# A change to a kernel

A Trainium2 kernel in Tile for eight cores. Each change is traced through the code before it is run; then its result is given, and at the end why.

## The inputs

From the reference program:

~~~python
D_MODEL = 1024
BATCH = 1
SEQ = 512
DEPTH = 2
HEAD_DIM = 64
MIX_WIDTH = D_MODEL
FOURIER_WIDTH = MIX_WIDTH // 2
N_HEADS = (MIX_WIDTH - FOURIER_WIDTH) // HEAD_DIM
N_KV_HEADS = 2
KV_GROUP = N_HEADS // N_KV_HEADS
WINDOW = 128
BLOCK = 128
ROPE_THETA = 10000.0
D_FF = 2816
CONV_WIDTH = 3
EPS = 1e-6
Q_COLS = N_HEADS * HEAD_DIM
KV_COLS = N_KV_HEADS * HEAD_DIM
IN_COLS = FOURIER_WIDTH + Q_COLS + 2 * KV_COLS
kernel_name = "hybrid_fourier_swa_convffn_encoder"
_drawn_inputs = setup_float32
def setup_float32(seed: int = 0) -> dict:
    key = jax.random.key(0)
    ks = jax.random.split(key, 16)
    f32 = jnp.float32
    res_scale = (2.0 * DEPTH) ** -0.5
    def nrm(k, shape, scale):
        return jax.random.normal(k, shape, f32) * scale
    return {
        "x": nrm(ks[0], (BATCH, SEQ, D_MODEL), 1.0),
        "norm1": 1.0 + nrm(ks[1], (DEPTH, D_MODEL), 0.02),
        "w_in": nrm(ks[2], (DEPTH, D_MODEL, IN_COLS), D_MODEL ** -0.5),
        "w_fourier": nrm(ks[3], (DEPTH, FOURIER_WIDTH, FOURIER_WIDTH), FOURIER_WIDTH ** -0.5),
        "b_fourier": nrm(ks[4], (DEPTH, FOURIER_WIDTH), 0.02),
        "q_norm": 1.0 + nrm(ks[5], (DEPTH, HEAD_DIM), 0.02),
        "k_norm": 1.0 + nrm(ks[6], (DEPTH, HEAD_DIM), 0.02),
        "sink": nrm(ks[7], (DEPTH, N_HEADS), 0.5),
        "g_fourier_out": 1.0 + nrm(ks[8], (DEPTH, FOURIER_WIDTH), 0.02),
        "g_attn_out": 1.0 + nrm(ks[9], (DEPTH, Q_COLS), 0.02),
        "w_o": nrm(ks[10], (DEPTH, MIX_WIDTH, D_MODEL), MIX_WIDTH ** -0.5 * res_scale),
        "norm2": 1.0 + nrm(ks[11], (DEPTH, D_MODEL), 0.02),
        "w_up": nrm(ks[12], (DEPTH, D_MODEL, 2 * D_FF), D_MODEL ** -0.5),
        "conv_w": nrm(ks[13], (DEPTH, CONV_WIDTH, 2 * D_FF), CONV_WIDTH ** -0.5),
        "conv_b": nrm(ks[14], (DEPTH, 2 * D_FF), 0.02),
        "w_down": nrm(ks[15], (DEPTH, D_FF, D_MODEL), D_FF ** -0.5 * res_scale),
    }
def setup_float32(seed=0):
    import zlib
    import numpy as np
    out = dict(_drawn_inputs(seed))
    spreads = {}
    factors = {'norm1': 3.169,
     'b_fourier': 3.3,
     'q_norm': 6.724,
     'k_norm': 7.362,
     'sink': 8.0,
     'g_fourier_out': 6.714,
     'g_attn_out': 5.834,
     'norm2': 5.515,
     'conv_b': 5.217}
    for name, (base, spread) in spreads.items():
        noise = np.random.default_rng([zlib.crc32(name.encode()), seed]).standard_normal(out[name].shape)
        drawn = base * np.exp(spread * noise) if base else spread * noise
        out[name] = __import__('jax').numpy.asarray(drawn.astype(out[name].dtype))
    for name, factor in factors.items():
        out[name] = (out[name] * factor).astype(out[name].dtype)
    return out
def setup_inputs():
    return {k: jnp.asarray(v).astype(jnp.bfloat16) for k, v in setup_float32(0).items()}
~~~

## The kernel

This version passes the check below.

~~~python
import numpy as np
import ml_dtypes
import concourse.bass as bass
from concourse import mybir
BF = mybir.dt.bfloat16
HF = mybir.dt.float16
F32 = mybir.dt.float32
I32 = mybir.dt.int32
ACTF = mybir.ActivationFunctionType
ALU = mybir.AluOpType
ALL = ("core_a", "core_b", "hbm")
GROUPS = [list(range(8))]
NEG = -60000.0
def input_shard_spec():
    return {"w_down": (None, ALL, None)}
def _tok(r, f):
    return 32 * r + f if f < 32 else 256 + 32 * r + (f - 32)
def _consts():
    bf = ml_dtypes.bfloat16
    n = 512
    own = np.array([[_tok(r, f) for f in range(64)] for r in range(8)])
    gtok = np.array([[[_tok(r, 4 * p + g) for g in range(4)] for p in range(16)] for r in range(8)]).reshape(128, 4)
    idx = np.arange(n)
    ang = 2.0 * np.pi * ((idx[:, None] * idx[None, :]) % n) / n
    C = np.cos(ang) / np.sqrt(n)
    S = np.sin(ang) / np.sqrt(n)
    dft = np.stack([C, -S], 0).reshape(2, 4, 128, n).transpose(2, 0, 1, 3)
    seq = np.zeros((8, 128, 4, 2, 64), np.float32)
    for r in range(8):
        seq[r, :, :, 0, :] = C[gtok][:, :, own[r]]
        seq[r, :, :, 1, :] = S[gtok][:, :, own[r]]
    d = 64
    inv = 1.0 / (10000.0 ** (np.arange(0, d, 2, dtype=np.float32) / d))
    a = own[:, None, :].astype(np.float32) * inv[None, :, None]
    cos = np.cos(a)
    sin = np.sin(a)
    cos64 = np.concatenate([cos, cos], 1)
    sin64 = np.concatenate([-sin, sin], 1)
    rope = np.stack([np.concatenate([cos64, cos64], 1), np.concatenate([sin64, sin64], 1)], 2)
    natural = own.reshape(-1)
    maskT = np.where(np.abs(own[:, :, None] - natural[None, None, :]) <= 128, 0.0, NEG)
    perm = np.zeros((128, 128))
    for i in range(128):
        j = i + 32 if (i % 64) < 32 else i - 32
        perm[j, i] = 1.0
    blk = np.zeros((128, 128))
    blk[:64, :64] = 1.0 / 64
    blk[64:, 64:] = 1.0 / 64
    eye = np.eye(128)
    dup = np.zeros((128, 128))
    swp = np.zeros((128, 128))
    for i in range(128):
        dup[i % 64, i] = 1.0
        swp[(i % 64 + 32) % 64, i] = 1.0
    mats = np.stack([eye, perm, blk, dup, swp], 1)
    selw = np.zeros((128, 136), np.float32)
    bck = np.zeros((8, 4, 128), np.float32)
    for hh in range(2):
        selw[64 * hh:64 * hh + 64, 8 + hh] = 1.0 / 64
        for j in range(4):
            bck[2 * j + hh, j, 64 * hh:64 * hh + 64] = 1.0
    return {
        "dft": dft.reshape(128, -1).astype(bf),
        "seq": seq.reshape(8 * 128, 512).astype(bf),
        "rope": rope.reshape(8 * 128, 128).astype(np.float32),
        "maskT": maskT.reshape(8 * 64, 512).astype(np.float16),
        "mats": mats.reshape(128, -1).astype(bf),
        "selw": selw.astype(np.float16),
        "bck": bck.reshape(8, -1).astype(np.float16),
    }
def kernel(tc, ins, outs):
    nc = tc.nc
    K = {k: nc.inline_tensor(v, name="cst_" + k) for k, v in _consts().items()}
    out = outs[0]
    pid = nc.sync.partition_id()
    from contextlib import ExitStack
    with ExitStack() as st:
        cp = st.enter_context(tc.sbuf_pool(name="const", bufs=1))
        wp = st.enter_context(tc.sbuf_pool(name="wts", bufs=1))
        ap = st.enter_context(tc.sbuf_pool(name="act", bufs=1))
        tp = st.enter_context(tc.sbuf_pool(name="tmp", bufs=1))
        tq = st.enter_context(tc.sbuf_pool(name="tmp2", bufs=2))
        pools = {t: st.enter_context(tc.psum_pool(name="ps" + t, bufs=n)) for t, n in (("a", 2), ("t", 4), ("b", 1), ("s", 1))}
        def ct(shape, dt, name):
            return cp.tile(shape, dt, name=name)
        dma = nc.sync.dma_start
        mats = ct([128, 5, 128], BF, "mats")
        nc.scalar.dma_start(out=mats[:].rearrange("p a b -> p (a b)"), in_=K["mats"][:, :])
        eye, perm, blk64, dupm, swpm = [mats[:, i, :] for i in range(5)]
        cmat = ct([128, 4, 128], BF, "cmat")
        one1k, one512, one1, epsm = [cmat[:, i, :] for i in range(4)]
        hi = float(ml_dtypes.bfloat16(1e-6))
        for ap_, v in ((one1k, 1.0 / 1024), (epsm, 0.0), (epsm[0:1], hi), (epsm[32:33], 1e-6 - hi),
                       (one512, 1.0 / 512), (one1, 1.0)):
            nc.vector.memset(ap_, v)
        prow1 = ct([16, 128], BF, "prow1")
        nc.scalar.dma_start(out=prow1[:], in_=ins["norm1"][:, :].rearrange("l (k p) -> (l k) p", p=128))
        xr = ct([64, 1024], BF, "xr")
        x2d = ins["x"][0]
        for h in range(2):
            dma(out=xr[32 * h:32 * h + 32, :], in_=x2d[bass.ds(pid * 32 + 256 * h, 32), :])
        prow2 = ct([16, 128], BF, "prow2")
        prow = ct([128, 128], BF, "prow")
        nc.gpsimd.memset(prow[:], 0.0)
        W = [{}, {}]
        for l in range(2):
            W[l]["up"] = wp.tile([128, 8, 2, 352], BF, name=f"wup{l}")
            W[l]["dn"] = wp.tile([128, 3, 1024], BF, name=f"wdn{l}")
        def load_in(l, parts):
            wi = ins["w_in"][l].rearrange("(k p) c -> p k c", p=128)
            res = []
            for nm in parts:
                lo, n = {"kv": (1024, 256), "u": (0, 512), "q": (512, 512)}[nm]
                W[l][nm] = wp.tile([128, 8, n], BF, name="w" + nm)
                for c in range(0, n, 256 if nm == "u" else n):
                    d = 256 if nm == "u" else n
                    res.append(dma(out=W[l][nm][:, :, c:c + d], in_=wi[:, :, lo + c:lo + c + d]))
            return res
        bfp = [ct([128, 512], BF, f"bfp{l}") for l in range(2)]
        for l in range(2):
            nc.gpsimd.memset(bfp[l][:], 0.0)
        def load_f(l):
            W[l]["f"] = wp.tile([128, 4, 512], BF, name="wf")
            return [dma(out=W[l]["f"][:], in_=ins["w_fourier"][l].rearrange("(k p) c -> p k c", p=128)),
                    dma(out=bfp[l][0:1, :], in_=ins["b_fourier"][l:l + 1, :])]
        def load_o(l):
            W[l]["of"] = wp.tile([128, 4, 1024], BF, name="wof")
            W[l]["oa"] = wp.tile([128, 4, 1024], BF, name="woa")
            return [dma(out=W[l]["of"][:], in_=ins["w_o"][l, 0:512, :].rearrange("(k p) c -> p k c", p=128))] + [
                dma(out=W[l]["oa"][64 * hh:64 * hh + 64],
                    in_=ins["w_o"][l, 512 + 256 * hh:768 + 256 * hh, :].rearrange("(i d) c -> d i c", d=64))
                for hh in range(2)]
        def load_up(l, gvs=(0, 1)):
            wu_ = ins["w_up"][l].rearrange("(k p) f -> p k f", p=128)
            return [dma(out=W[l]["up"][:, :, gv, :], in_=wu_[:, :, bass.ds(pid * 352 + 2816 * gv, 352)]) for gv in gvs]
        def load_dn(l):
            wd_ = ins["w_down"][l]
            return [dma(out=W[l]["dn"][:, 0:2, :], in_=wd_[0:256, :].rearrange("(j p) c -> p j c", p=128)),
                    dma(out=W[l]["dn"][0:96, 2, :], in_=wd_[256:352, :])]
        load_in(0, ["kv"])
        prowq = ct([4, 64], BF, "prowq")
        dma(out=prowq[0:2, :], in_=ins["q_norm"][:, :])
        dma(out=prowq[2:4, :], in_=ins["k_norm"][:, :])
        rope = ct([128, 2, 64], F32, "rope")
        dma(out=rope[:].rearrange("p a b -> p (a b)"), in_=K["rope"][bass.ds(pid * 128, 128), :])
        load_in(0, ["u", "q"])
        selw = ct([128, 136], HF, "selw")
        dma(out=selw[:], in_=K["selw"][:, :])
        bck = ct([128, 4, 128], HF, "bck")
        nc.gpsimd.memset(bck[:], 0.0)
        dma(out=bck[0:8].rearrange("p a b -> p (a b)"), in_=K["bck"][:, :])
        seq = ct([128, 4, 128], BF, "seq")
        dma(out=seq[:].rearrange("p a b -> p (a b)"), in_=K["seq"][bass.ds(pid * 128, 128), :])
        kkt = ct([128, 2, 2, 512], HF, "kkt")
        kk = [[kkt[:, l, hh, :] for hh in range(2)] for l in range(2)]
        qq = ct([128, 2, 4, 64], HF, "qq")
        def load_mask(l):
            return [dma(out=kkt[o, l, hh, :], in_=K["maskT"][bass.ds(pid * 64, 64), :])
                    for hh, o in ((0, slice(64, 128)), (1, slice(0, 64)))]
        load_mask(0)
        sinkb = ct([128, 16], BF, "sinkb")
        sk = ins["sink"].tensor if hasattr(ins["sink"], "tensor") else ins["sink"]
        dma(out=sinkb[:], in_=bass.AP(tensor=sk, offset=0, ap=[[0, 128], [1, 16]]))
        dft = [ct([128, 2, 4, 256], BF, f"dft{e}") for e in range(2)]
        crow = ct([8, 2, 352], BF, "crow")
        def load_rest():
            r = [dma(out=dft[e][:], in_=K["dft"][:, :].rearrange("p (a b c) -> p a b c", a=2, b=4)[:, :, :, 256 * e:256 * e + 256])
                 for e in range(2)]
            r += load_f(0)
            r.append(dma(out=prow[32:40, :], in_=ins["g_fourier_out"][:, :].rearrange("l (k p) -> (l k) p", p=128)))
            for l in range(2):
                for hh in range(2):
                    r.append(dma(out=prow[40 + 4 * l:44 + 4 * l, 64 * hh:64 * hh + 64],
                                 in_=ins["g_attn_out"][l, 256 * hh:256 * hh + 256].rearrange("(i d) -> i d", d=64)))
            r += load_o(0)
            r.append(dma(out=prow2[:], in_=ins["norm2"][:, :].rearrange("l (k p) -> (l k) p", p=128)))
            r.append(dma(out=crow[0:6], in_=ins["conv_w"][:, :, :].rearrange("l t (g c) -> (l t) g c", g=2)[:, :, bass.ds(pid * 352, 352)]))
            r.append(dma(out=crow[6:8], in_=ins["conv_b"][:, :].rearrange("l (g c) -> l g c", g=2)[:, :, bass.ds(pid * 352, 352)]))
            return r + load_up(0) + load_dn(0)
        ones64 = ct([128, 64], BF, "ones64")
        nc.vector.memset(ones64[:], 1.0)
        dum = ct([128, 4], F32, "dum")
        selb_eye = ct([128, 128], HF, "eyh")
        nc.gpsimd.tensor_copy(selb_eye[:], eye)
        for hh, o in ((0, slice(64, 128)), (1, slice(0, 64))):
            nc.gpsimd.tensor_scalar(qq[o, hh], eye[o, o].unsqueeze(1).to_broadcast([64, 4, 64]), -NEG, None, ALU.mult)
        def psum(shape, dt=F32, tag="a"):
            return pools[tag].tile(shape, dt, name="p" + tag, tag=tag)
        def warm(n, tag="t"):
            pw = psum([128, 512], F32, tag)
            for _ in range(n):
                nc.tensor.matmul(pw[:], eye, mats[:, 0:4, :], start=True, stop=True)
        def gate(d):
            tc.add_manual_dep(d.ins, cc.last_trigger.ins.name,
                              mybir.DependencyInfo(mybir.DependencyClass.Sync, mybir.DependencyReason.DATA),
                              reason="bulk load after the send")
        st.enter_context(tc.manual_schedule(engines={mybir.EngineType.PE, mybir.EngineType.Activation}))
        nc.scalar.activation(dum[:, 2:3], ones64[:, 0:1], ACTF.Sqrt)
        xT = ap.tile([128, 8, 64], F32, name="xT0")
        pn_ = psum([128, 16], BF, "s")
        nc.tensor.transpose(pn_[:], prow1[:], eye[0:16, 0:16])
        par1 = ct([128, 16], F32, "par1")
        nc.scalar.copy(par1[:], pn_[:])
        for e in range(2):
            pt = psum([128, 4, 64], BF)
            for k in range(4):
                nc.tensor.transpose(pt[:, k, :], xr[:, 512 * e + 128 * k:512 * e + 128 * k + 128], eye[0:64, 0:64])
            nc.vector.tensor_copy(xT[:, 4 * e:4 * e + 4], pt[:])
        sinkf = ct([128, 8], F32, "sinkf")
        nsink = ct([128, 8], F32, "nsink")
        par = ct([128, 128], F32, "par")
        cpar = ct([128, 6, 8], F32, "cpar")
        ctab = ct([128, 2, 2, 2, 64], F32, "ctab")
        def params_qk():
            parq = ct([64, 4], BF, "parq")
            pp_ = psum([64, 4], BF, "t")
            nc.tensor.transpose(pp_[:], prowq[:], eye[0:4, 0:4])
            nc.vector.tensor_copy(parq[:], pp_[:])
            warm(2)
            pq_ = psum([128, 2, 4], F32, "t")
            for a_ in range(2):
                nc.tensor.matmul(pq_[:, a_, :], (dupm, swpm)[a_][0:64, :], parq[:], start=True, stop=True)
            gq = ct([128, 2, 4], F32, "gq")
            nc.vector.tensor_copy(gq[:], pq_[:])
            for l in range(2):
                for qi in (1, 0):
                    for cs in range(2):
                        nc.gpsimd.tensor_scalar(ctab[:, l, qi, cs, :], rope[:, cs, :],
                                                gq[:, cs, 2 * qi + l:2 * qi + l + 1],
                                                0.125 if qi == 0 else 1.0, ALU.mult, ALU.mult)
        def params_sink():
            for i2 in range(2):
                hs = slice(64 * i2, 64 * i2 + 64)
                src = sinkb[hs].rearrange("p (c i) -> p i c", i=2)[:, i2]
                nc.vector.tensor_copy(sinkf[hs], src)
                nc.vector.tensor_scalar(nsink[hs], src, -1.0, None, ALU.mult)
        def params_rest():
            pp_ = psum([128, 128], BF, "t")
            nc.tensor.transpose(pp_[:], prow[:], eye)
            nc.vector.tensor_copy(par[:], pp_[:])
        par2 = ct([128, 16], F32, "par2")
        def params_norm2():
            pp_ = psum([128, 16], BF, "t")
            nc.tensor.transpose(pp_[:], prow2[:], eye[0:16, 0:16])
            nc.vector.tensor_copy(par2[:], pp_[:])
        def params_conv():
            pc_ = psum([128, 6, 8], BF, "t")
            for gv in range(2):
                for j in range(3):
                    sz = 128 if j < 2 else 96
                    nc.tensor.transpose(pc_[0:sz, 3 * gv + j, :], crow[:, gv, 128 * j:128 * j + sz], eye[0:8, 0:8])
            cv_, pv_ = [t_[:].rearrange("p (g j) c -> p g j c", g=2) for t_ in (cpar, pc_)]
            nc.scalar.copy(cv_[:, :, 0:2], pv_[:, :, 0:2])
            nc.scalar.copy(cv_[0:96, :, 2], pv_[0:96, :, 2])
        def newton(pss, out_dt, name):
            v = tp.tile([128, 64], F32, name="nv_" + name)
            y = tp.tile([128, 64], F32, name="ny_" + name)
            z = tp.tile([128, 64], out_dt, name="nz_" + name)
            t = tp.tile([128, 64], F32, name="nt_" + name)
            V = nc.vector
            V.tensor_scalar(y[:].bitcast(I32), pss.bitcast(I32), -0.5, 1597463007.0, ALU.mult, ALU.add)
            for it in range(2):
                V.tensor_tensor(t[:], y[:], y[:], ALU.mult)
                V.scalar_tensor_tensor(t[:], t[:], -0.5, pss, ALU.mult, ALU.mult)
                V.scalar_tensor_tensor((z if it else y)[:], t[:], 1.5, y[:], ALU.add, ALU.mult)
            return z
        def root(pss, out_dt, name):
            rt = tp.tile([128, 64], F32, name="rt_" + name)
            nc.scalar.activation(rt[:], pss, ACTF.Sqrt)
            z = tp.tile([128, 64], out_dt, name="rz_" + name)
            with nc.allow_low_precision(reason="the factor is a matmul operand"):
                nc.vector.reciprocal(z[:], rt[:])
            return z
        def norm(src, nk, ones, g, hname, rs_fn=root, nwarm=0, after=None, each=None, parts=None, pre=None, dve=False):
            sq = tp.tile([128, nk, 64], BF, name="sq" + str(nk))
            if dve:
                yc = tp.tile([128, nk, 64], HF, name="yc")
                nc.vector.tensor_copy(yc[:], src)
                src = yc[:]
            xg = tp.tile([128, nk, 64], F32, name="xg" + str(nk))
            pss = psum([128, 64], F32, "s")
            nc.tensor.matmul(pss[:], epsm, ones64[:], start=True, stop=False)
            for k0, k1 in parts or ([(0, 4)] if nk == 4 else [(0, 4), (4, 8)]):
                sl, hk = slice(k0, k1), k1 - k0
                if dve:
                    nc.vector.tensor_tensor(sq[:, sl], src[:, sl], src[:, sl], ALU.mult)
                else:
                    nc.scalar.activation(sq[:, sl], src[:, sl], ACTF.Square)
                (nc.gpsimd if nk == 8 else nc.vector).tensor_tensor(xg[:, sl], src[:, sl], g[:, sl].unsqueeze(2).to_broadcast([128, hk, 64]), ALU.mult)
                for k in range(k0, k1):
                    nc.tensor.matmul(pss[:], ones, sq[:, k, :], start=False, stop=(k == nk - 1))
            if pre:
                pre()
            if nwarm:
                warm(nwarm)
            rs = rs_fn(pss[:], F32, "n")
            if after:
                after()
            h = ap.tile([128, nk, 64], HF, name=hname)
            hk = nk // 2
            for e in range(2):
                sl = slice(hk * e, hk * e + hk)
                nc.vector.tensor_tensor(h[:, sl], xg[:, sl], rs[:].unsqueeze(1).to_broadcast([128, hk, 64]), ALU.mult)
                if each:
                    each(e, h[:, sl])
            return h
        def dummy(f, col):
            nc.scalar.activation(dum[:, col:col + 1], ones64[:, 0:1], f)
        uvs = [ap.tile([64, 642], BF, name=f"uvs{l}") for l in range(2)]
        uvg = [ap.tile([128, 4, 642], BF, name=f"uvg{l}") for l in range(2)]
        ks = [ap.tile([128, 64], HF, name=f"ks{l}") for l in range(2)]
        hg = [ap.tile([128, 2, 8, 4, 64], HF, name=f"hg{l}") for l in range(2)]
        dp = [ap.tile([128, 8, 4, 64], BF, name=f"dp{e}") for e in range(2)]
        dg = [ap.tile([128, 2, 8, 256], BF, name=f"dg{l}") for l in range(2)]
        og = [dg[0][0:64].rearrange("p e r c -> p (e r c)"), hg[0][0:64].rearrange("p e r k c -> p (e r k c)").bitcast(BF)]
        og = [o.rearrange("p (r c) -> p r c", r=8) for o in og]
        shared = [t for l in range(2) for t in (uvg[l][:], kk[l][0][0:64], kk[l][1][64:128], hg[l][:], dg[l][:])]
        cc = st.enter_context(tc.collective(replica_groups=GROUPS, shared_outs=shared, sems=20))
        semi = iter(cc.sems)
        def bcast(dst, src, **kw):
            s = next(semi)
            inc = cc.remote_dma_broadcast_einops(dst, src, remote_sem=s, **kw)
            cc.wait_inc(s, inc, acquire=[dst])
        for l in range(2):
            w = W[l]
            uv65 = uvs[l][:, 512:642].rearrange("t (h c) -> t h c", h=2)
            nc.gpsimd.memset(uv65[:, :, 64:65], 1.0)
            h = norm(xT[:], 8, one1k, par1[:, 8 * l:8 * l + 8], "h1", nwarm=4 * l, parts=[(0, 4), (4, 6), (6, 8)] if l else None,
                     pre=None if l else params_qk)
            def rotate(psx, n, qi, sumw):
                kb = tp.tile([128, n, 64], HF, name=f"kb{n}")
                sq = tp.tile([128, n, 64], HF, name=f"sqk{n}")
                nc.scalar.activation(sq[:], psx[:], ACTF.Square)
                nc.scalar.copy(kb[:], psx[:])
                t1 = tp.tile([128, n, 64], F32, name=f"t1_{n}")
                t2 = tp.tile([128, n, 64], F32, name=f"t2_{n}")
                cb = [ctab[:, l, qi, cs, :].unsqueeze(1).to_broadcast([128, n, 64]) for cs in range(2)]
                nc.vector.tensor_tensor(t1[:], kb[:], cb[0], ALU.mult)
                def sums():
                    pss = psum([128, 64], F32, "s")
                    nc.tensor.matmul(pss[:], epsm, ones64[:], start=True, stop=False)
                    for i in range(n):
                        nc.tensor.matmul(pss[:], sumw(i), sq[:, i, :], start=False, stop=(i == n - 1))
                    prot = psum([128, n, 64], F32, "t")
                    nc.tensor.matmul(prot[:].rearrange("p a b -> p (a b)"), perm, kb[:].rearrange("p a b -> p (a b)"),
                                     start=True, stop=True)
                    nc.vector.tensor_tensor(t2[:], prot[:], cb[1], ALU.mult)
                    nc.vector.tensor_tensor(t1[:], t1[:], t2[:], ALU.add)
                    return pss
                return t1, sums
            psk = psum([128, 1, 64])
            for k in range(8):
                nc.tensor.matmul(psk[:, 0, :], w["kv"][:, k, 0:128], h[:, k, :], start=(k == 0), stop=(k == 7))
            tk, ksums = rotate(psk, 1, 1, lambda i: blk64)
            psv = psum([64, 2, 64], F32, "b")
            def v_proj():
                for k in range(8):
                    nc.tensor.matmul(psv[:].rearrange("t a b -> t (a b)"), h[:, k, :], w["kv"][:, k, 128:256],
                                     start=(k == 0), stop=(k == 7))
            def k_chain():
                pssk = ksums()
                rk = root(pssk[:], F32, "k")
                nc.vector.tensor_tensor(ks[l][:], tk[:, 0, :], rk[:], ALU.mult)
                for hh in range(2):
                    hs = slice(64 * hh, 64 * hh + 64)
                    bcast(kk[l][hh][hs, :].rearrange("p (r f) -> p r f", r=8), ks[l][hs, :], repeat="R p f -> S p R f")
            def q_proj(mid=None):
                psq = psum([128, 4, 64])
                for i in range(4):
                    if i == 2 and mid:
                        mid()
                    for hh in range(2):
                        c0 = 256 * hh + 64 * i
                        for k in range(8):
                            nc.tensor.matmul(psq[64 * hh:64 * hh + 64, i, :], w["q"][:, k, c0:c0 + 64],
                                             h[:, k, :], start=(k == 0), stop=(k == 7))
                return rotate(psq, 4, 0, lambda i: selw[:, 8 - 2 * i:136 - 2 * i])
            def q_sums(qsums):
                pssq = qsums()
                rq = root(pssq[:], HF, "q")
                dummy(ACTF.Exp, 3)
                return rq
            def q_out(tq_, rq):
                pbk = psum([128, 4, 64], F32, "t")
                for i in range(4):
                    nc.tensor.matmul(pbk[:, i, :], bck[:, i, :], rq[:], start=True, stop=True)
                for hh in range(2):
                    hs = slice(64 * hh, 64 * hh + 64)
                    nc.vector.tensor_tensor(qq[hs, hh], tq_[hs], pbk[hs], ALU.mult)
            def u_proj(e):
                psu = psum([64, 256], F32, "t")
                for k in range(8):
                    nc.tensor.matmul(psu[:], h[:, k, :], w["u"][:, k, 256 * e:256 * e + 256], start=(k == 0), stop=(k == 7))
                if e == 0:
                    nc.scalar.copy(uvs[l][:, 0:256], psu[:])
                else:
                    nc.vector.tensor_copy(uvs[l][:, 256:512], psu[:])
                cs_ = slice(0, 256) if e == 0 else slice(256, 642)
                bcast(uvg[l][:, :, cs_], uvs[l][:, cs_], repeat="R (p g) c -> S (R p) g c", sizes={"g": 4})
            if l == 0:
                v_proj()
                k_chain()
                nc.scalar.copy(uv65[:, :, 0:64], psv[:])
                for d in load_rest():
                    gate(d)
                u_proj(0)
                u_proj(1)
                tq_, qsums = q_proj()
                warm(2, "a")
                rq = q_sums(qsums)
                warm(2, "a")
                q_out(tq_, rq)
            else:
                tq_, qsums = q_proj(k_chain)
                for d in load_o(1) + load_up(1, (1,)) + load_dn(1):
                    gate(d)
                v_proj()
                nc.scalar.copy(uv65[:, :, 0:64], psv[:])
                rq = q_sums(qsums)
                u_proj(0)
                q_out(tq_, rq)
                u_proj(1)
            def dft_seq():
                psz = psum([128, 4, 128], F32, "b")
                for c in range(4):
                    for g in range(4):
                        nc.tensor.matmul(psz[:, c, :], uvg[l][:, g, 128 * c:128 * c + 128], seq[:, g, :],
                                         start=(g == 0), stop=(g == 3))
                zt = tp.tile([128, 4, 128], BF, name="zt")
                (nc.vector.tensor_copy if l else nc.scalar.copy)(zt[:], psz[:])
                return zt
            def dft_feat():
                psf = psum([128, 4, 64], F32, "b")
                for m in range(4):
                    for c in range(4):
                        for cs in range(2):
                            nc.tensor.matmul(psf[:, m, :], dft[m // 2][:, cs, c, 128 * (m % 2):128 * (m % 2) + 128],
                                             zt[:, c, 64 * cs:64 * cs + 64], start=(c == 0 and cs == 0),
                                             stop=(c == 3 and cs == 1))
                fb = tp.tile([128, 4, 64], BF, name="fb")
                nc.vector.tensor_copy(fb[:], psf[:])
                return fb
            if l == 0:
                zt = dft_seq()
            mx = tp.tile([128, 4], F32, name="mx")
            def scores(ix):
                hh, p = ix // 2, ix % 2
                pS = psum([128, 512])
                nc.tensor.matmul(pS[:], qq[:, hh, 2 * p:2 * p + 2, :], kk[l][hh], start=True, stop=True)
                nc.vector.tensor_reduce(mx[:, ix:ix + 1], pS[:], mybir.AxisListType.X, ALU.max)
            mb = tp.tile([128, 4], BF, name="mb")
            mf = tp.tile([128, 4], F32, name="mf")
            D = tp.tile([128, 4, 128], BF, name="D")
            es = tp.tile([128, 4], F32, name="es")
            def neg_max(hh):
                cs_ = slice(2 * hh, 2 * hh + 2)
                nc.vector.scalar_tensor_tensor(mf[:, cs_], mx[:, cs_], -1.0, nsink[:, 4 * l + 2 * hh:4 * l + 2 * hh + 2],
                                               ALU.mult, ALU.min)
                for ix in range(2 * hh, 2 * hh + 2):
                    nc.scalar.activation(D[:, ix, :], eye, ACTF.Copy, scale=mf[:, ix:ix + 1])
            pT = []
            def scoresT(g):
                t_ = psum([128, 512], F32, "t")
                for hh in range(2):
                    nc.tensor.matmul(t_[:, 256 * hh:256 * hh + 256],
                                     kk[l][hh].rearrange("p (q g) -> p g q", g=4)[:, g],
                                     qq[:, hh].rearrange("p a b -> p (a b)"), start=(hh == 0), stop=False)
                pT.append(t_)
            if l == 0:
                params_sink()
            scores(0)
            scores(1)
            scoresT(0)
            scoresT(1)
            scores(2)
            neg_max(0)
            scoresT(2)
            scoresT(3)
            scores(3)
            neg_max(1)
            if l == 0:
                fb = dft_feat()
            nc.vector.tensor_copy(mb[:], mf[:])
            nc.vector.tensor_tensor(es[:], sinkf[:, 4 * l:4 * l + 4], mb[:], ALU.add)
            nc.scalar.activation(es[:], es[:], ACTF.Exp)
            if l == 1:
                zt = dft_seq()
            PT = []
            def exps(gs):
                for g in gs:
                    nc.tensor.matmul(pT[g][:], one1, D[:].rearrange("p a b -> p (a b)"), start=False, stop=True)
                    P = tp.tile([128, 512], BF, name=f"PT{g}")
                    nc.scalar.activation(P[:], pT[g][:], ACTF.Exp)
                    PT.append(P)
            exps(range(4))
            if l == 1:
                fb = dft_feat()
            else:
                params_rest()
            psy = psum([128, 4, 64], F32, "b")
            for m in range(4):
                nc.tensor.matmul(psy[:, m, :], bfp[l][:, 128 * m:128 * m + 128], ones64[:], start=True, stop=False)
                for c in range(4):
                    nc.tensor.matmul(psy[:, m, :], w["f"][:, c, 128 * m:128 * m + 128], fb[:, c, :],
                                     start=False, stop=(c == 3))
            pY = psum([128, 2, 2, 65], F32, "a")
            for g in range(4):
                for hh in range(2):
                    for p in range(2):
                        nc.tensor.matmul(pY[:, p, hh, :], PT[g][:, 256 * hh + 128 * p:256 * hh + 128 * p + 128],
                                         uvg[l][:, g, 512 + 65 * hh:577 + 65 * hh],
                                         start=(g == 0 and hh == 0 and p == 0),
                                         stop=(g == 3 and hh == 1 and p == 1))
            yfn = norm(psy[:], 4, one512, par[:, 32 + 4 * l:36 + 4 * l], "yfn", rs_fn=newton, dve=True,
                       after=lambda: dummy(ACTF.Sqrt, 2))
            den = tp.tile([128, 2, 2], F32, name="den")
            nc.vector.tensor_tensor(den[:], pY[:, :, :, 64], es[:].rearrange("q (hh p) -> q p hh", p=2), ALU.add)
            nc.vector.reciprocal(den[:], den[:])
            yq = tp.tile([128, 2, 2, 64], HF, name="yq")
            nc.vector.tensor_tensor(yq[:], pY[:, :, :, 0:64], den[:].unsqueeze(3).to_broadcast([128, 2, 2, 64]), ALU.mult)
            yas = []
            for c in range(2):
                ya = psum([128, 4, 64], HF, "t")
                for p in range(2):
                    nc.tensor.transpose(ya[:, 2 * p:2 * p + 2, :].rearrange("p a b -> p (a b)"),
                                        yq[:, p].rearrange("q h d -> q (h d)"), selb_eye[:])
                yas.append(ya)
            yan = ap.tile([128, 4, 64], HF, name="yan")
            nc.vector.tensor_tensor(yan[:], yas[0][:], par[:, 40 + 4 * l:44 + 4 * l].unsqueeze(2).to_broadcast([128, 4, 64]),
                                    ALU.mult)
            sqa = tp.tile([128, 4, 64], BF, name="sq4")
            nc.scalar.activation(sqa[:], yas[1][:], ACTF.Square)
            pso = psum([128, 8, 64], F32, "b")
            for m in range(8):
                for c in range(4):
                    nc.tensor.matmul(pso[:, m, :], w["of"][:, c, 128 * m:128 * m + 128], yfn[:, c, :],
                                     start=(c == 0), stop=(c == 3))
                if m == 3:
                    pss = psum([128, 64], F32, "s")
                    nc.tensor.matmul(pss[:], epsm, ones64[:], start=True, stop=False)
                    for k in range(4):
                        nc.tensor.matmul(pss[:], one512, sqa[:, k, :], start=False, stop=(k == 3))
                    ra = root(pss[:], F32, "a")
            xf = ap.tile([128, 8, 64], F32, name="xf")
            nc.vector.tensor_tensor(xf[:], xT[:], pso[:], ALU.add)
            x2 = ap.tile([128, 8, 64], F32, name="x2")
            ta = tp.tile([128, 8, 64], F32, name="ta")
            for e in range(2):
                pso = psum([128, 4, 64], F32, "a")
                for m in range(4):
                    for c in range(4):
                        m0 = 512 * e + 128 * m
                        nc.tensor.matmul(pso[:, m, :], w["oa"][:, c, m0:m0 + 128], yan[:, c, :],
                                         start=(c == 0), stop=(c == 3))
                sl = slice(4 * e, 4 * e + 4)
                nc.vector.tensor_tensor(ta[:, sl], pso[:], ra[:].unsqueeze(1).to_broadcast([128, 4, 64]), ALU.mult)
                nc.vector.tensor_tensor(x2[:, sl], xf[:, sl], ta[:, sl], ALU.add)
            def send(e, hs):
                bcast(hg[l][:, e], hs, repeat="R p k f -> S p R k f")
            if l == 0:
                params_norm2()
            norm(x2[:], 8, one1k, par2[:, 8 * l:8 * l + 8], "h2", nwarm=6, each=send,
                 after=lambda: dummy(ACTF.Silu, 0))
            if l == 0:
                for d in load_in(1, ["kv", "q", "u"]) + load_mask(1) + load_f(1) + load_up(1, (0,)):
                    gate(d)
                params_conv()
            warm(4)
            hv = hg[l][:].rearrange("p e r k (h f) -> p e k h r f", h=2)
            tiles = [(j, gv) for j in range(3) for gv in range(2)]
            pu = {}
            def up(ti, e):
                j, gv = tiles[ti]
                sz = 128 if j < 2 else 96
                if e == 0:
                    pu[ti] = psum([128, 512], F32, "t")
                for k in range(4):
                    nc.tensor.matmul(pu[ti][0:sz, :], w["up"][:, 4 * e + k, gv, 128 * j:128 * j + sz], hv[:, e, k],
                                     start=(e == 0 and k == 0), stop=(e == 1 and k == 3))
            acts, cvs = [], {}
            def conv(ti):
                j, gv = tiles[ti]
                sz = 128 if j < 2 else 96
                p_ = pu[ti]
                cp_ = cpar[0:sz, 3 * gv + j, :]
                ctap = [cp_[:, 3 * l + t:3 * l + t + 1] for t in range(3)]
                t = tq.tile([128, 512], F32, name="cv%d" % gv)
                nc.scalar.activation(t[0:sz, :], p_[0:sz, :], ACTF.Identity, bias=cp_[:, 6 + l:7 + l], scale=ctap[1])
                nc.vector.scalar_tensor_tensor(t[0:sz, 1:512], p_[0:sz, 0:511], ctap[0],
                                               t[0:sz, 1:512], ALU.mult, ALU.add)
                nc.vector.scalar_tensor_tensor(t[0:sz, 0:511], p_[0:sz, 1:512], ctap[2],
                                               t[0:sz, 0:511], ALU.mult, ALU.add)
                if gv == 0:
                    cvs[j] = t
                else:
                    sg = tq.tile([128, 512], F32, name="sg")
                    nc.scalar.activation(sg[0:sz, :], cvs[j][0:sz, :], ACTF.Silu)
                    cvs[j] = sg
                    at = tp.tile([128, 512], BF, name=f"at{j}")
                    eng = nc.vector if j == 2 else nc.gpsimd
                    eng.tensor_tensor(at[0:sz, :], cvs[j][0:sz, :], t[0:sz, :], ALU.mult)
                    acts.append(at)
            for ti in range(3):
                up(ti, 0)
            for ti in range(3):
                up(ti, 1)
                conv(ti)
            for ti in range(3, 6):
                up(ti, 0)
                up(ti, 1)
                conv(ti)
            dummy(ACTF.Sqrt, 2)
            pds = {}
            def down(m, js):
                if js[0] == 0:
                    pds[m] = psum([128, 512], F32, "aabstttt"[m])
                for j in js:
                    sz = 128 if j < 2 else 96
                    nc.tensor.matmul(pds[m][:], w["dn"][0:sz, j, 128 * m:128 * m + 128], acts[j][0:sz, :],
                                     start=(j == 0), stop=(j == 2))
            def evac(m):
                dst = dp[m // 4][:].rearrange("p s m (h f) -> p m h s f", h=2)[:, m % 4]
                src = pds[m][:].rearrange("p (h s f) -> p h s f", h=2, s=8)
                if m % 2:
                    nc.vector.tensor_copy(dst, src)
                else:
                    nc.scalar.copy(dst, src)
            def a2a(e):
                bcast(dg[l][:, e], dp[e][:].rearrange("p s m f -> p s (m f)"), rearrange="R p S c -> S p R c")
            for m in range(7):
                down(m, (0, 1))
            for m in range(8):
                down(m, (2,) if m < 7 else (0, 1, 2))
                evac(m)
                if m == 3:
                    a2a(0)
            a2a(1)
            xT = ap.tile([128, 8, 64], F32 if l == 0 else BF, name=f"xT{l + 1}")
            for k0, k1 in ((0, 4), (4, 6), (6, 8)):
                e, n, c0 = k0 // 4, k1 - k0, 64 * (k0 % 4)
                px = psum([128, n, 64], F32, "a" if e else "b")
                for r in range(8):
                    nc.tensor.matmul(px[:].rearrange("p a b -> p (a b)"), eye, dg[l][:, e, r, c0:c0 + 64 * n],
                                     start=(r == 0), stop=(r == 7))
                sl = slice(k0, k1)
                nc.vector.tensor_tensor(xT[:, sl], x2[:, sl], px[:], ALU.add)
                if l == 0:
                    if e == 0:
                        warm(5)
                    continue
                po = psum([64, 128 * n], BF, "t")
                for k in range(n):
                    nc.tensor.transpose(po[:, 128 * k:128 * k + 128], xT[:, k0 + k, :], eye)
                ob = ap.tile([64, 128 * n], BF, name=f"ob{k0}")
                nc.vector.tensor_copy(ob[:], po[:])
                o0 = 128 * (k0 % 4)
                bcast(og[e][:, :, o0:o0 + 128 * n], ob[:], repeat="R p c -> S p R c")
                for h_ in range(2):
                    nc.sync.dma_start(
                        out=out[0, 256 * h_:256 * h_ + 256, 128 * k0:128 * k1].rearrange("(r f) c -> f r c", f=32),
                        in_=og[e][32 * h_:32 * h_ + 32, :, o0:o0 + 128 * n])
~~~

## The check

Each version is built for the chip and then run in the instruction-level simulator with its race detector on. The run must end, and the outputs must be finite and agree with the reference within bounds. A version can fail by a data race, a semaphore race, a deadlock, NaN or inf, wrong values, a read of memory that it has not written, or a refusal by the build. The simulator fills memory that was never written with NaN and refuses most reads of bytes that still belong to an earlier tile. Tile gives a tile its slot at its first write; tiles of one tag take their slots in the order in which the code first writes them, while other ready work may be reordered; a deadlock over slots is found when the kernel is built.

## Change 1, to the kernel above

~~~diff
--- before.py
+++ after.py
@@ -412,14 +412,14 @@
                 q_out(tq_, rq)
             else:
                 tq_, qsums = q_proj(k_chain)
-                for d in load_o(1) + load_up(1, (1,)) + load_dn(1):
-                    gate(d)
                 v_proj()
                 nc.scalar.copy(uv65[:, :, 0:64], psv[:])
                 rq = q_sums(qsums)
                 u_proj(0)
                 q_out(tq_, rq)
                 u_proj(1)
+                for d in load_o(1) + load_up(1, (1,)) + load_dn(1):
+                    gate(d)
             def dft_seq():
                 psz = psum([128, 4, 128], F32, "b")
                 for c in range(4):
@@ -457,7 +457,10 @@
                 nc.vector.scalar_tensor_tensor(mf[:, cs_], mx[:, cs_], -1.0, nsink[:, 4 * l + 2 * hh:4 * l + 2 * hh + 2],
                                                ALU.mult, ALU.min)
                 for ix in range(2 * hh, 2 * hh + 2):
-                    nc.scalar.activation(D[:, ix, :], eye, ACTF.Copy, scale=mf[:, ix:ix + 1])
+                    if hh == 0:
+                        nc.scalar.activation(D[:, ix, :], eye, ACTF.Copy, scale=mf[:, ix:ix + 1])
+                    else:
+                        nc.vector.tensor_scalar(D[:, ix, :], eye, mf[:, ix:ix + 1], None, ALU.mult)
             pT = []
             def scoresT(g):
                 t_ = psum([128, 512], F32, "t")
@@ -493,16 +496,11 @@
                     nc.scalar.activation(P[:], pT[g][:], ACTF.Exp)
                     PT.append(P)
             exps(range(4))
+            dummy(ACTF.Sqrt, 2)
             if l == 1:
                 fb = dft_feat()
             else:
                 params_rest()
-            psy = psum([128, 4, 64], F32, "b")
-            for m in range(4):
-                nc.tensor.matmul(psy[:, m, :], bfp[l][:, 128 * m:128 * m + 128], ones64[:], start=True, stop=False)
-                for c in range(4):
-                    nc.tensor.matmul(psy[:, m, :], w["f"][:, c, 128 * m:128 * m + 128], fb[:, c, :],
-                                     start=False, stop=(c == 3))
             pY = psum([128, 2, 2, 65], F32, "a")
             for g in range(4):
                 for hh in range(2):
@@ -511,8 +509,12 @@
                                          uvg[l][:, g, 512 + 65 * hh:577 + 65 * hh],
                                          start=(g == 0 and hh == 0 and p == 0),
                                          stop=(g == 3 and hh == 1 and p == 1))
-            yfn = norm(psy[:], 4, one512, par[:, 32 + 4 * l:36 + 4 * l], "yfn", rs_fn=newton, dve=True,
-                       after=lambda: dummy(ACTF.Sqrt, 2))
+            psy = psum([128, 4, 64], F32, "b")
+            for m in range(4):
+                nc.tensor.matmul(psy[:, m, :], bfp[l][:, 128 * m:128 * m + 128], ones64[:], start=True, stop=False)
+                for c in range(4):
+                    nc.tensor.matmul(psy[:, m, :], w["f"][:, c, 128 * m:128 * m + 128], fb[:, c, :],
+                                     start=False, stop=(c == 3))
             den = tp.tile([128, 2, 2], F32, name="den")
             nc.vector.tensor_tensor(den[:], pY[:, :, :, 64], es[:].rearrange("q (hh p) -> q p hh", p=2), ALU.add)
             nc.vector.reciprocal(den[:], den[:])
@@ -530,21 +532,11 @@
                                     ALU.mult)
             sqa = tp.tile([128, 4, 64], BF, name="sq4")
             nc.scalar.activation(sqa[:], yas[1][:], ACTF.Square)
-            pso = psum([128, 8, 64], F32, "b")
-            for m in range(8):
-                for c in range(4):
-                    nc.tensor.matmul(pso[:, m, :], w["of"][:, c, 128 * m:128 * m + 128], yfn[:, c, :],
-                                     start=(c == 0), stop=(c == 3))
-                if m == 3:
-                    pss = psum([128, 64], F32, "s")
-                    nc.tensor.matmul(pss[:], epsm, ones64[:], start=True, stop=False)
-                    for k in range(4):
-                        nc.tensor.matmul(pss[:], one512, sqa[:, k, :], start=False, stop=(k == 3))
-                    ra = root(pss[:], F32, "a")
-            xf = ap.tile([128, 8, 64], F32, name="xf")
-            nc.vector.tensor_tensor(xf[:], xT[:], pso[:], ALU.add)
+            yfn = norm(psy[:], 4, one512, par[:, 32 + 4 * l:36 + 4 * l], "yfn", dve=True)
+            pss = psum([128, 64], F32, "s")
             x2 = ap.tile([128, 8, 64], F32, name="x2")
             ta = tp.tile([128, 8, 64], F32, name="ta")
+            psa = []
             for e in range(2):
                 pso = psum([128, 4, 64], F32, "a")
                 for m in range(4):
@@ -552,9 +544,25 @@
                         m0 = 512 * e + 128 * m
                         nc.tensor.matmul(pso[:, m, :], w["oa"][:, c, m0:m0 + 128], yan[:, c, :],
                                          start=(c == 0), stop=(c == 3))
+                psa.append(pso)
+                if e == 0:
+                    nc.tensor.matmul(pss[:], epsm, ones64[:], start=True, stop=False)
+                    for k in range(4):
+                        nc.tensor.matmul(pss[:], one512, sqa[:, k, :], start=False, stop=(k == 3))
+                    ra = root(pss[:], F32, "a")
+            for e in range(2):
                 sl = slice(4 * e, 4 * e + 4)
-                nc.vector.tensor_tensor(ta[:, sl], pso[:], ra[:].unsqueeze(1).to_broadcast([128, 4, 64]), ALU.mult)
-                nc.vector.tensor_tensor(x2[:, sl], xf[:, sl], ta[:, sl], ALU.add)
+                nc.vector.tensor_tensor(ta[:, sl], psa[e][:], ra[:].unsqueeze(1).to_broadcast([128, 4, 64]), ALU.mult)
+                (nc.vector, nc.gpsimd)[e].tensor_tensor(ta[:, sl], ta[:, sl], xT[:, sl], ALU.add)
+            for e in range(2):
+                sl = slice(4 * e, 4 * e + 4)
+                pso = psum([128, 4, 64], F32, "t")
+                for m in range(4):
+                    for c in range(4):
+                        m0 = 512 * e + 128 * m
+                        nc.tensor.matmul(pso[:, m, :], w["of"][:, c, m0:m0 + 128], yfn[:, c, :],
+                                         start=(c == 0), stop=(c == 3))
+                nc.vector.tensor_tensor(x2[:, sl], ta[:, sl], pso[:], ALU.add)
             def send(e, hs):
                 bcast(hg[l][:, e], hs, repeat="R p k f -> S p R k f")
             if l == 0:
@@ -636,6 +644,15 @@
                     a2a(0)
             a2a(1)
             xT = ap.tile([128, 8, 64], F32 if l == 0 else BF, name=f"xT{l + 1}")
+            def to_out(k0, k1):
+                e, n = k0 // 4, k1 - k0
+                po = psum([64, 128 * n], BF, "t")
+                for k in range(n):
+                    nc.tensor.transpose(po[:, 128 * k:128 * k + 128], xT[:, k0 + k, :], eye)
+                ob = ap.tile([64, 128 * n], BF, name=f"ob{k0}")
+                nc.vector.tensor_copy(ob[:], po[:])
+                o0 = 128 * (k0 % 4)
+                bcast(og[e][:, :, o0:o0 + 128 * n], ob[:], repeat="R p c -> S p R c")
             for k0, k1 in ((0, 4), (4, 6), (6, 8)):
                 e, n, c0 = k0 // 4, k1 - k0, 64 * (k0 % 4)
                 px = psum([128, n, 64], F32, "a" if e else "b")
@@ -644,18 +661,16 @@
                                      start=(r == 0), stop=(r == 7))
                 sl = slice(k0, k1)
                 nc.vector.tensor_tensor(xT[:, sl], x2[:, sl], px[:], ALU.add)
-                if l == 0:
-                    if e == 0:
-                        warm(5)
-                    continue
-                po = psum([64, 128 * n], BF, "t")
-                for k in range(n):
-                    nc.tensor.transpose(po[:, 128 * k:128 * k + 128], xT[:, k0 + k, :], eye)
-                ob = ap.tile([64, 128 * n], BF, name=f"ob{k0}")
-                nc.vector.tensor_copy(ob[:], po[:])
-                o0 = 128 * (k0 % 4)
-                bcast(og[e][:, :, o0:o0 + 128 * n], ob[:], repeat="R p c -> S p R c")
-                for h_ in range(2):
-                    nc.sync.dma_start(
-                        out=out[0, 256 * h_:256 * h_ + 256, 128 * k0:128 * k1].rearrange("(r f) c -> f r c", f=32),
-                        in_=og[e][32 * h_:32 * h_ + 32, :, o0:o0 + 128 * n])
+                if e == 0:
+                    if l == 0:
+                        warm(4)
+                    else:
+                        to_out(0, 4)
+            if l == 1:
+                to_out(4, 6)
+                to_out(6, 8)
+                for e in range(2):
+                    for h_ in range(2):
+                        nc.sync.dma_start(
+                            out=out[0, 256 * h_:256 * h_ + 256, 512 * e:512 * e + 512].rearrange("(r f) c -> f r c", f=32),
+                            in_=og[e][32 * h_:32 * h_ + 32])
~~~

### Trace

1. The diff, in its order.
 - Layer 1: the `gate` loop over `load_o(1) + load_up(1, (1,)) + load_dn(1)` moves from before `v_proj()` to after `u_proj(1)`. It touches the slots `wof` and `woa` and the tiles `wup1` and `wdn1`.
 - `neg_max`: for `hh == 1`, `D[:, 2:4, :]` is written by `nc.vector.tensor_scalar` in place of the ACT copy.
 - `dummy(ACTF.Sqrt, 2)` is added after `exps`.
 - `psy` (tag "b") moves after `pY` (tag "a").
 - The `yfn` norm moves after `sqa` and takes `root` in place of `newton`. It uses `sq4`, `xg4`, `yc`, `rt_n`, `rz_n` and PSUM tag "s".
 - The `wof` product moves last, into two tag "t" tiles. The `woa` product goes first into two tag "a" tiles held in `psa`. `xf` is dropped, and `ta` gathers the attention part plus `xT`, one half on GpSimd.
 - The matmuls into the second "s" tile and `ra` move inside the `woa` loop at `e == 0`.
 - The output part becomes `to_out`, with the four output DMAs at the end.

2. Gate move. `gate(d)` ties each load to `cc.last_trigger`. At the new place that is the send of `u_proj(1)` rather than the last K send. The previous readers of `wof` and `woa` are layer 0 matmuls, and the new readers are the layer 1 output products, which come after `u_proj(1)` in the text. Can the send depend on one of these loads? It needs `uvs[1]`, `h` and `w["u"]`, none of which is in the list. No cycle closes here.

3. `neg_max`. The operands of `nc.vector.tensor_scalar(D[:, ix, :], eye, mf[:, ix:ix + 1], None, ALU.mult)` are a bf16 SBUF output, a bf16 SBUF input and an fp32 `[128, 1]` scalar. The VectorE page of the Trainium skill allows a per-partition scalar at its own dtype. `mf[:, 2:4]` is written just before by the same engine, and Tile sees that dependency through the tile accesses. The reader of all four parts of `D` is the matmul in `exps`, after both `neg_max` calls. Closed.

4. `dummy(ACTF.Sqrt, 2)` writes `dum[:, 2:3]`, which exists and feeds nothing. Later ACT functions in the block are Square and Sqrt. Closed.

5. `psy` after `pY`. Tag "b" has one slot. In layer 0 its sequence up to `psy` is `psv`, `psz`, `psf`, `psy`, and `psf` is read by the copy into `fb` before `psy` starts. Tag "a" has two slots: the four `scores` tiles are each read by `tensor_reduce`, then `pY` takes one. `bfp`, `w["f"]` and `fb` are written earlier. The `pY` group opens with one `start` at `g == 0, hh == 0, p == 0` in its own bank, as before. Closed.

6. Slots around the moved norm, by name. Tiles of `tp` are created with `name=` and no tag, and that pool has `bufs=1`. Does the name choose the slot? `ct` creates every constant through one `cp.tile(shape, dt, name=name)` call in a pool of one buffer, and all those constants live together, so slots must be separated by name. Equal names then share one slot.

7. Equal names near the change. Inside `norm`, `sq = tp.tile([128, nk, 64], BF, name="sq" + str(nk))` with `nk = 4` gives `sq4`. The attention side has `sqa = tp.tile([128, 4, 64], BF, name="sq4")`. These are two tiles on one slot. In the old order the norm's `sq` was written first, and its four matmuls came before `sqa` needed the slot. In the new order the first writes are:
 - `nc.scalar.activation(sqa[:], yas[1][:], ACTF.Square)` comes first, so `sqa` takes the slot;
 - `nc.vector.tensor_tensor(sq[:, sl], src[:, sl], src[:, sl], ALU.mult)`, inside the `yfn` norm, comes second and needs the slot released.

8. When is `sqa` released? Its only readers are `nc.tensor.matmul(pss[:], one512, sqa[:, k, :], ...)` for `k` = 0 to 3, now under `if e == 0` of the `woa` loop. That loop stands after the `yfn = norm(...)` call. So the DVE write of `sq` waits for four matmuls written later.

9. Can those four matmuls run early? Two things hold them back.
 - PE is in `tc.manual_schedule(engines={mybir.EngineType.PE, ...})`. If that keeps the written order, PE meets the norm's `nc.tensor.matmul(pss[:], ones, sq[:, k, :], ...)` before them, and those wait for `sq`.
 - Independently, `psum([128, 64], F32, "s")` has one buffer. The norm's "s" tile is first written by its `epsm` matmul; the attention "s" tile is first written later, in the `woa` loop. The second cannot get the bank until the norm's tile is released. That release needs the norm's `ones` matmuls over `sq` and the Sqrt that reads the sum.

10. The cycle, written out: the DVE write of the norm's `sq` waits for the `sq4` slot; that waits for the four matmuls over `sqa`; they write the second "s" tile, which waits for the first "s" tile; that waits for the norm's matmuls over `sq`; those wait for the DVE write. It needs no particular reordering, since the order of first writes in both tags is fixed by the code. It arises in layer 0, the first trip.

11. Could the first "s" tile be taken in the other order? The assignment `pss = psum([128, 64], F32, "s")` stands after the norm call, and its first write is later still, at `e == 0`. The norm's `epsm` matmul is written before it. The slot order cannot flip.

12. The remaining places. `psa[0]` and `psa[1]` take the two "a" slots once `pY` has been read by `den` and `yq`; both are released by the `ta` products. The two "t" tiles for `wof` follow the `ya` tiles among four slots. On GpSimd, `ta[:, 4:8] + xT[:, 4:8]` has SBUF operands only, which suits the PSUM page's rule that GpSimd cannot touch PSUM. The DVE sums take one PSUM input each. `rt_n` and `rz_n` are fp32 `[128, 64]`, the same shape as the other norms use. Closed.

13. Output. `to_out(0, 4)`, `to_out(4, 6)` and `to_out(6, 8)` send the same three column ranges as before: 0 to 512 of `og[0]`, then 0 to 256 and 256 to 512 of `og[1]`. Broadcasts per layer are 2 for K, 2 for `uvg`, 2 for `hg` and 2 for `dg`, so 16 plus 3 is 19, within `sems=20`. Each final DMA reads `[32, 8, 512]`, which matches the rearranged `out` slice. Closed.

14. Weighing. The one fault is the cycle through the `sq4` slot and the single "s" bank. It does not depend on timing, and no race or wrong value can be reached before it, because slot allocation happens while the kernel is built. The forecast is a deadlock found at build time, in layer 0 at the `yfn` norm's write of `sq`.

Verdict before the run: it deadlocks (chance of passing: 3 in 100).

### Result

The version deadlocked.

~~~text
concourse.bass_interp.DeadlockException: Deadlock detected!
Tile sq4_621 (needed by I-627, InstTensorTensor from kernel.py::286) is waiting for a slot of tag 'sq4' (without tag= or offset=, a tile's tag is its name) of pool 'tmp' (bufs=1); all of that tag's slots are held by sq4_619.
If the tiles on a line above must be live at the same time, raise bufs= for their tag or give some of them another tag.
Core 0, ins I-629, InstMatmult from kernel.py::291 deadlocked waiting for instruction I-627, InstTensorTensor from kernel.py::286 to complete in instruction I-629
Core 0, ins I-630, InstMatmult from kernel.py::291 deadlocked waiting for instruction I-627, InstTensorTensor from kernel.py::286 to complete in instruction I-630
Core 0, ins I-630, InstMatmult from kernel.py::291 deadlocked waiting for instruction I-629, InstMatmult from kernel.py::291 to start in instruction I-630
Core 0, ins I-631, InstMatmult from kernel.py::291 deadlocked waiting for instruction I-630, InstMatmult from kernel.py::291 to start in instruction I-631
Core 0, ins I-634, InstActivation from kernel.py::269 deadlocked waiting for instruction I-632, InstMatmult from kernel.py::291 to complete in instruction I-634
Core 0, ins I-636, InstReciprocal from kernel.py::272 deadlocked waiting for instruction I-634, InstActivation from kernel.py::269 to complete in instruction I-636
Core 0, ins I-638, InstTensorTensor from kernel.py::303 deadlocked waiting for instruction I-636, InstRecipr
~~~

## Trying a fix

Steps 7 to 10 found this fault: sq4_619 is `sqa`, sq4_621 is the norm's `sq`, and I-627 is its square at line 286. The message is cut at `InstRecipr`. The repair tried here separates the two slots; renaming `sqa` does so without changing the new order.

~~~diff
--- before.py
+++ after.py
@@ -531,5 +531,5 @@
             nc.vector.tensor_tensor(yan[:], yas[0][:], par[:, 40 + 4 * l:44 + 4 * l].unsqueeze(2).to_broadcast([128, 4, 64]),
                                     ALU.mult)
-            sqa = tp.tile([128, 4, 64], BF, name="sq4")
+            sqa = tp.tile([128, 4, 64], BF, name="sqa")
             nc.scalar.activation(sqa[:], yas[1][:], ACTF.Square)
             yfn = norm(psy[:], 4, one512, par[:, 32 + 4 * l:36 + 4 * l], "yfn", dve=True)
~~~

The write of `sq` no longer waits for the readers of `sqa`. The norm can finish and release its "s" bank, after which the attention sums can run. The new slot takes 512 bytes per partition, while the dropped `xf` took 2048, so space should suffice. No other name meets `sqa`. The remaining risk is a fault hidden behind the build failure, perhaps in the reordered output or PSUM use, but their dependencies close in the printed order. Chance of passing: 90 in 100.

The patched version passed the check.

The patched version passes, which confirms that the shared name was the fault and that nothing hidden behind it fails this check; it was not run on a chip. The patch cures the fault, adds no order and keeps the whole change. It gives up 512 bytes per partition for the slot of its own. Moving the attention sums ahead of the norm would be another place to mend, but that was not run.

## Why change 1 failed

The rule comes from the message: a tile without a tag or offset takes its name as tag, and in a pool with `bufs=1` the later tile waits for every use of the earlier one.

In the first kernel each tile's readers were written before the other's first write: the norm's matmuls before the `Square` into `sqa`, and the matmuls over `sqa` before the next layer's norm. The change put the second write between the first tile and its readers, and those readers in turn need the norm to release the one "s" bank, which it cannot do without that write.

On a chip. The build stops while the instructions are being ordered, so no program exists and nothing reaches a chip.

The trace in hindsight. Steps 7 to 10 decided it, and they hold. Step 12 says "The DVE sums take one PSUM input each"; the sum of `ta` and `xT` on `nc.vector` at `e == 0` takes none, so the count is at most one and the closure stands. Recounted: 8 broadcasts per layer, twice, plus 3 is 19 of 20 semaphores; four `one512` matmuls read `sqa`; four "a" score tiles use two slots.

Step 6 inferred from `ct` that a name selects the slot; the message confirms it. Step 9 left open whether PE keeps written order; the message's waits of one matmul for the start of the one before it fit that, and the "s" bank held the attention sums back in any case. The pass of the patched version supports the closures of steps 2 to 5, 12 and 13.

To carry over. When a block moves past another in a pool with `bufs=1`, expand computed names such as `"sq" + str(nk)`, list the tiles that share each name, and check that no reader of the first waits for the second's first write, whether through data, through another slot or through the kept order of an engine. In straight code, readers written before that write are safe unless they wait, through another slot or a dependency added by hand, for work written after it; readers written after it need this check.
